# A change to a kernel

A Trainium2 kernel in raw Bass. Each change is traced through the code before it is run; then its result is given, and at the end why.

## The inputs

From the reference program:

~~~python
D_MODEL = 2048
BATCH = 1
SEQ = 512
DEPTH = 1
DEC_BATCH = 8
DEC_SEQ = 1
PAST_LEN = 512
PAGE_SIZE = 128
ATTN_HEADS = 8
ATTN_HEAD_DIM = 128
IDX_HEADS = 16
IDX_HEAD_DIM = 64
TOPK_MAX = 256
Q_BLOCK = 128
RET_HEADS = 8
RET_DK = 128
RET_DV = 128
RET_CHUNK = 128
ROPE_BASE = 10000.0
D_FF = 4 * D_MODEL
EPS = 1e-6
MIX_WIDTH = ATTN_HEADS * ATTN_HEAD_DIM + RET_HEADS * RET_DV
PROJ_SPLITS = (ATTN_HEADS * ATTN_HEAD_DIM, ATTN_HEAD_DIM, ATTN_HEAD_DIM,
               IDX_HEADS * IDX_HEAD_DIM, IDX_HEAD_DIM, IDX_HEADS,
               RET_HEADS * RET_DK, RET_HEADS * RET_DK, RET_HEADS * RET_DV, RET_HEADS * RET_DV)
PROJ_WIDTH = sum(PROJ_SPLITS)
kernel_name = 'dsa_retention_parallel_hybrid_step'
_drawn_inputs = setup_inputs
def setup_inputs(seed: int = 0) -> dict:
    key = jax.random.key(seed)
    ks = jax.random.split(key, 17)
    n_pages = PAST_LEN // PAGE_SIZE
    used = DEC_BATCH * n_pages
    n_pool = used + max(1, used // 4)
    f32 = jnp.float32
    gamma = 1.0 - jnp.exp2(-5.0 - jnp.arange(RET_HEADS, dtype=f32))
    ret_std = jnp.sqrt(1.0 / (1.0 - gamma ** 2)) * (RET_DK ** -0.5)
    page_table = jax.random.permutation(ks[6], n_pool)[:used].reshape(DEC_BATCH, n_pages).astype(jnp.int32)
    return {
        'x_prompt': jax.random.normal(ks[0], (BATCH, SEQ, D_MODEL), f32),
        'x_sample': jax.random.normal(ks[1], (DEC_BATCH, DEC_SEQ, D_MODEL), f32),
        'cache_k': jax.random.normal(ks[2], (n_pool, PAGE_SIZE, ATTN_HEAD_DIM), f32),
        'cache_v': jax.random.normal(ks[3], (n_pool, PAGE_SIZE, ATTN_HEAD_DIM), f32),
        'cache_idx_k': jax.random.normal(ks[4], (n_pool, PAGE_SIZE, IDX_HEAD_DIM), f32),
        'state_ret': jax.random.normal(ks[5], (DEC_BATCH, RET_HEADS, RET_DK, RET_DV), f32) * ret_std[None, :, None, None],
        'page_table': page_table,
        'norm1_g': 1.0 + 0.02 * jax.random.normal(ks[7], (D_MODEL,), f32),
        'w_in': jax.random.normal(ks[8], (D_MODEL, PROJ_WIDTH), f32) * (D_MODEL ** -0.5),
        'idx_k_norm_g': 1.0 + 0.02 * jax.random.normal(ks[9], (IDX_HEAD_DIM,), f32),
        'idx_k_norm_b': 0.02 * jax.random.normal(ks[10], (IDX_HEAD_DIM,), f32),
        'w_out': jax.random.normal(ks[11], (MIX_WIDTH, D_MODEL), f32) * (MIX_WIDTH ** -0.5),
        'norm2_g': 1.0 + 0.02 * jax.random.normal(ks[12], (D_MODEL,), f32),
        'w_up': jax.random.normal(ks[13], (D_MODEL, D_FF), f32) * (D_MODEL ** -0.5),
        'w_down': jax.random.normal(ks[14], (D_FF, D_MODEL), f32) * (D_FF ** -0.5),
        'final_norm_g': 1.0 + 0.02 * jax.random.normal(ks[15], (D_MODEL,), f32),
    }
def setup_inputs(seed=0):
    import zlib
    import numpy as np
    out = dict(_drawn_inputs(seed))
    spreads = {}
    factors = {'norm2_g': 3.364, 'final_norm_g': 2.733}
    for name, (base, spread) in spreads.items():
        noise = np.random.default_rng([zlib.crc32(name.encode()), seed]).standard_normal(out[name].shape)
        drawn = base * np.exp(spread * noise) if base else spread * noise
        out[name] = __import__('jax').numpy.asarray(drawn.astype(out[name].dtype))
    for name, factor in factors.items():
        out[name] = (out[name] * factor).astype(out[name].dtype)
    return out
~~~

## The kernel

This version passes the check below. Parts that the changes do not touch are left out, as marked.

~~~python
from contextlib import ExitStack, contextmanager
import concourse.bass as bass
from concourse import mybir
P = 128
D = 2048
KT = D // P
NP_, NS = 512, 8
T = NP_ + NS
HT = T // 2
QB = NP_ // P
NH = 8
IH, ID = 16, 64
TOPK = 128
PAGES = 4
CL = PAGES * P
CW = CL + 2
DFF = 4 * D
CH = 8
NCHUNK = DFF // (CH * P)
THIRDS = (0, 32, 64)
K3 = THIRDS[2] + NS
EPS = 1e-6
MASKED = -1e30
TAKEN = -3.0e38
OFF_QA, OFF_KA, OFF_VA, OFF_QI = 0, 1024, 1152, 1280
OFF_KI, OFF_QR, OFF_KR, OFF_VR, OFF_GR = 2304, 2384, 3408, 4432, 5456
KIWI = ID + IH
RING = 4
TILE_QI, TILE_QA, TILE_VA, TILE_HEAD, TILE_OUT, TILE_MLP = 2, 10, 18, 19, 51, 67
TAKEN0 = 2
UNITS = 2 * TILE_MLP + NCHUNK * (2 * CH + KT)
LAST_TILE, LAST_UNIT = TILE_MLP + 24 * (NCHUNK - 1), UNITS - 2 * CH - KT
PIECES = [(0, 1, 0, 0), (1, 1, 2, 1), (0, 2, 0, 1), (0, 3, 1, 0), (1, 2, 3, 0), (0, 4, 1, 1), (0, 5, 2, 0), (1, 3, 3, 1)]
ACT_PIECES = 3
F32, F32R, BF16, I32 = mybir.dt.float32, mybir.dt.float32r, mybir.dt.bfloat16, mybir.dt.int32
ALU = mybir.AluOpType
ACT = mybir.ActivationFunctionType
X = mybir.AxisListType.X
def unit_of(tile):
    return 2 * tile
class Chain:
    def __init__(self, eng, sem):
        self.eng, self.sem, self.n, self.at = eng, sem, 0, 0
    def __call__(self, ins):
        ins.then_inc(self.sem, 1)
        self.n += 1
        self.eng.wait_ge(self.sem, self.at + self.n)
    def mark(self, ins):
        ins.then_inc(self.sem, 1)
        self.n += 1
        return self.n
    def wait(self, n):
        self.eng.wait_ge(self.sem, self.at + n)
    @contextmanager
    def loop(self, count, per):
        at, n = self.at, self.n
        with self.eng.Fori(0, count) as i:
            self.at, self.n = at + i * per, n
            yield i
            assert self.n - n == per, f"{self.n - n} steps in a round, not {per}"
        self.at, self.n = at, n + count * per
def build(nc, x_prompt, x_sample, cache_k, cache_v, cache_idx_k, state_ret, page_table, norm1_g, w_in,
# ... lines 63 to 65 left out
    with ctx:
        BASE = 16512
        def at(name, offset, shape, dt=F32):
            return nc.alloc_sbuf_tensor_at(name, shape, dt, offset=BASE + offset)
        def sem(name):
            return ctx.enter_context(nc.semaphore(name))
        a_hi = at("a_hi", 0, [P, KT, T], F32R)
        a_lo = at("a_lo", 33280, [P, KT, T], F32R)
        w_raw = at("w_raw", 66560, [P, 2, 8, P])
        w_hi = at("w_hi", 74752, [P, RING, 8, P], F32R)
        w_lo = at("w_lo", 91136, [P, RING, 8, P], F32R)
# ... lines 77 to 80 left out
        x_in = at("x_in", M0, [P, QB, D])
# ... lines 82 to 96 left out
        vt = at("vt", R0 + 9856, [P, T])
# ... lines 98 to 107 left out
        for name, shape, dt, nbytes in (
# ... lines 109 to 112 left out
            if name == "am":
                AM_OFFSET = o - 174080
            small[name] = at(name, o, shape, dt)
            o += nbytes
        const, ones, gcol, rb, kt, vtok, vs, kit, wi, am, st, pt_i = small.values()
# ... lines 118 to 121 left out
        xs_in = at("xs_in", H0, [NS, D])
# ... lines 123 to 128 left out
        kiwi = at("kiwi", H0 + 11296, [KIWI, T])
# ... lines 130 to 132 left out
        score = at("score", H0, [P, QB - 1, NP_])
        score_s = at("score_s", H0 + 6144, [NS, CW])
# ... lines 135 to 162 left out
        G = ctx.enter_context(nc.psum_tensor("product", [P, 4, 512], F32))
        B = ctx.enter_context(nc.psum_tensor("banks", [P, 4, 512], F32))
        def pair(p, rows=P):
            return G[0:rows, 2 * p:2 * p + 2, 0:HT]
        def halves(x):
            return x.rearrange("p (a b) -> p a b", a=2)
        def one(i):
            return bass.ds(i, 1)
        def row(x, i):
            return x[:, one(i), :].rearrange("p o n -> p (o n)")
        QOFF = [0, 128, 384, 768]
        KOFF = [0, 512, 896, 1152]
        xt_dram = nc.dram_tensor("x_transposed", (P, KT, T), F32).ap()
        s_raw = [sem(f"weights_loaded_{u}") for u in range(2)]
        s_hi, s_lo, s_used = sem("weights_hi"), sem("weights_lo"), sem("weights_used")
# ... lines 178 to 191 left out
                "sample_dots", "sample_relu", "sample_weighed", "sample_scores", "sample_mask", "sample_q",
                "kpages_turned", "sample_k", "sample_qk", "mask_spread", "sample_max", "sample_exp", "sample_p",
                "own_diag", "sample_p_turned", "sample_o"))
        (s_qc, s_swap, s_rq, s_rk, s_xp, s_xd, s_nm, s_exp, s_pn, s_dh, s_rs, s_rst, s_rso, s_rv, s_vbd, s_sq,
         s_th, s_hs, s_head) = (
            sem(n) for n in (
                "head_q", "halves_swapped", "ret_q", "ret_k", "head_bank_full", "head_bank_taken", "head_max",
                "head_exp", "head_p", "decay_loaded", "state_loaded", "prompt_state_stored",
                "sample_state_stored", "ret_v", "values_diagonal", "ret_squared", "gate_tanh",
                "ret_sqrt", "head_done"))
        (s_t1h, s_t1p, s_t1, s_xb, s_n2, s_n2m, s_n2v, s_n2s, s_rb2, s_t2h, s_t2, s_b, s_nf, s_nfm, s_nfv, s_nfs, s_yt,
         s_yx, s_ye, s_out, s_rn, s_chain) = (
            sem(n) for n in (
                "mixed_hi", "mixed_lo_pool", "mixed_lo", "x_back", "sum2", "sum2_spread", "var2", "sqrt2", "rms2_ready", "h2_hi",
                "h2_lo", "hidden_ready", "sumf", "sumf_spread", "varf", "sqrtf", "y_scaled", "y_turned",
                "y_taken", "y_stored", "rmsf_ready", "vector_step"))
        s_fin = [sem("rows_scaled_vector"), sem("rows_scaled_scalar")]
        block = ctx.enter_context(nc.Block())
        @block.sync
        def _(sp):
            def load_unit(slot, n, src, cols=P):
                if not isinstance(n, int) or n >= 2:
                    sp.wait_ge(s_lo, n - 1)
                sp.dma_start(w_raw[:, slot, :, 0:cols], src.rearrange("(k p) c -> p k c", p=P)).then_inc(s_raw[slot], 16)
            def rows(w, half, col, cols=P):
                return w[half * 1024:half * 1024 + 1024, bass.ds(col, cols)]
# ... lines 218 to 228 left out
            def qi_unit(i, u):
                load_unit(u % 2, unit_of(TILE_QI) + 4 * i + u, rows(w_in, u % 2, OFF_QI + 256 * i + P * (u // 2)))
            def load_page(j, *caches):
                page = sp.value_load(pt_i[0:1, one(j)])
                for dst, cache, s in caches:
                    sp.dma_start(dst[:, one(j), :], cache[one(page), :, :].rearrange("a p d -> p a d")).then_inc(s, 16)
# ... lines 235 to 287 left out
            sp.wait_ge(s_out, 16 * (2 * QB + 1))
        @block.gpsimd
        def _(pool):
            def low(n, slot, raw, cols=P):
                pool.wait_ge(s_hi, n + 1)
                pool.wait_ge(s_raw[raw], 16 * (n // 2 + 1) if isinstance(n, int) else 0)
                nc.gpsimd.tensor_tensor(w_lo[:, slot, :, 0:cols], w_raw[:, raw, :, 0:cols],
                                        w_hi[:, slot, :, 0:cols].bitcast(F32), ALU.subtract).then_inc(s_lo, 1)
            for n in range(6):
                low(n, n % RING, n % 2, KIWI if n in (2, 3) else P)
            def low_units(first, last):
                with pool.Fori(0, (last - first) // RING) as i:
                    for u in range(RING):
                        slot, raw = (first + u) % RING, u % 2
                        pool.wait_ge(s_hi, first + 4 * i + u + 1)
                        pool.wait_ge(s_raw[raw], 16 * (2 * i + (first + u) // 2 + 1))
                        nc.gpsimd.tensor_tensor(w_lo[:, slot, :, :], w_raw[:, raw, :, :],
                                                w_hi[:, slot, :, :].bitcast(F32), ALU.subtract).then_inc(s_lo, 1)
            low_units(6, unit_of(TILE_OUT) + 4)
            for k in range(NH):
                pool.wait_ge(s_t1h, k + 1)
                nc.gpsimd.tensor_tensor(a_lo[:, k, :], mix[:, k, :], a_hi[:, k, :].bitcast(F32), ALU.subtract
                                        ).then_inc(s_t1p, 1)
            low_units(unit_of(TILE_OUT) + 4, UNITS)
        @block.tensor
        def _(pe):
            def unit(n, slot, hi, lo, out, first, last, k0=0, cols=P, ready=None, ready_at=0):
                pe.wait_ge(s_lo, n + 1)
                for k in range(8):
                    if ready is not None:
                        if ready is s_t1:
                            pe.wait_ge(*((s_t1p, k0 + k + 1) if k0 + k < NH else (s_t1, k0 + k + 1 - NH)))
                        else:
                            pe.wait_ge(ready, ready_at + k0 + k + 1)
                    for part, (w, a) in enumerate(((w_hi, hi), (w_hi, lo), (w_lo, hi))):
                        for half in range(2):
                            last_mm = nc.tensor.matmul(
                                out[:, half, :], w[:, slot, k, 0:cols], a[:, k0 + k, half * HT:(half + 1) * HT],
                                start=(first and k == 0 and part == 0), stop=(last and k == 7 and part == 2))
                return last_mm
            def tile(m, m_static, n, base_unit, cols=P, ready=None, between=None):
                out = pair(m_static % 2)[0:cols]
                if m_static >= 2:
                    pe.wait_ge(s_evac, m - 1)
                a = unit(n, base_unit % RING, a_hi, a_lo, out, True, False, 0, cols, ready)
                a.then_inc(s_used, 1)
                if between:
                    between()
                b = unit(n + 1, (base_unit + 1) % RING, a_hi, a_lo, out, False, True, 8, cols, ready)
                b.then_inc(s_used, 1)
            def turn(out, x, n):
                return nc.tensor.transpose(out, x, ident[0:n, 0:n])
            def mm(out, lhsT, rhs, start=True, stop=True):
                return nc.tensor.matmul(out, lhsT, rhs, start=start, stop=stop, skip_group_check=True)
# ... lines 342 to 353 left out
                    for r in range(4):
                        last = turn(B[:, q, r * P:(r + 1) * P], x_in[:, tb, (4 * q + r) * P:(4 * q + r + 1) * P], P)
                    last.then_inc(s_xt, 1)
            tile(0, 0, 0, 0, ready=s_a0)
            def spread_rms():
                pe.wait_ge(s_diag, 1)
                for tb in range(QB):
                    mm(B[:, 0, tb * P:(tb + 1) * P], ones[:, :], rdiag[:, tb, :])
                mm(B[:, 1, 0:NS], ones[0:NS, :], rdiag[0:NS, 4, 0:NS]).then_inc(s_rbm, 1)
            def turn_tokens(nth, src, rows_, m, b):
                pe.wait_ge(s_evac, m + 1)
                for tb in range(QB):
                    last = turn(B[:, b, tb * rows_:(tb + 1) * rows_], src[:, tb * P:(tb + 1) * P], rows_)
                last.then_inc(s_y, 1)
                turn(B[0:NS, b + 1, 0:rows_], src[:, NP_:T], rows_).then_inc(s_y, 1)
            def turn_kiwi():
                pe.wait_ge(s_rbd, 1)
                turn_tokens(1, kiwi, KIWI, 1, 0)
            def turn_index_keys():
                pe.wait_ge(s_ln, 1)
                pe.wait_ge(s_yd, 4)
                for tb in range(QB):
                    last = turn(B[:, 0, tb * P:(tb + 1) * P], ki_dup[:, tb, :], P)
                last.then_inc(s_kit, 1)
                turn(B[:, 1, 0:NS], ki_dup[0:NS, 4, :], NS)
                turn(B[:, 1, NS:2 * NS], zw[:, :, :].rearrange("b c h -> b (c h)"), NS).then_inc(s_kit, 1)
            def qi_tile(t, **kw):
                tile(TILE_QI + t, TILE_QI + t, unit_of(TILE_QI + t), unit_of(TILE_QI + t), **kw)
            tile(1, 1, 2, 2, KIWI, between=spread_rms)
            qi_tile(0, between=lambda: turn_tokens(0, kt, P, 0, 2))
            qi_tile(1, between=turn_kiwi)
            with pe.Fori(0, 2) as i:
                for u in range(2):
# ... lines 387 to 449 left out
            def turn_sample_probs():
                pe.wait_ge(s_ps, 1)
                for g in range(PAGES):
                    last = turn(B[:, 0, g * 64:(g + 1) * 64], p_s[:, g * P:(g + 1) * P], 64)
                last.then_inc(s_apt, 1)
                pe.wait_ge(s_dg, 1)
                mm(B[0:NS, 1, 0:64], fold, diag_s[:, :]).then_inc(s_apt, 1)
# ... lines 457 to 460 left out
                for g in range(PAGES):
                    mm(B[:, 0, NH * b:NH * b + NH], vpages[:, PAGES * b + g, :], pt_s[:, g, NH * b:NH * b + NH],
                       start=(g == 0), stop=(g == PAGES - 1))
            turn_tokens(2, vt, P, TILE_VA, 2)
            pe.wait_ge(s_yd, 6)
            mm(B[:, 1, 0:64], vs[:, :], pown_s[:, :]).then_inc(s_so, 1)
            with pe.Fori(0, NH) as i:
                m0, n0 = TILE_HEAD + 4 * i, unit_of(TILE_HEAD) + 8 * i
                e0 = 24 * i
                def head_tile(u, between=None):
                    tile(m0 + u, TILE_HEAD + u, n0 + 2 * u, unit_of(TILE_HEAD) + 2 * u, between=between)
                def fill(e):
                    pe.wait_ge(s_xd, e0 + TAKEN0 + max(e - 3, 0))
                    return e % 4
# ... lines 475 to 535 left out
            for n, (t, half) in enumerate(((0, 0), (1, 0), (0, 1), (1, 1))):
                if half == 0:
                    pe.wait_ge(s_evac, TILE_OUT + t - 1)
                n += unit_of(TILE_OUT)
                unit(n, n % RING, a_hi, a_lo, pair((TILE_OUT + t) % 2), half == 0, half == 1, 8 * half,
                     ready=s_t1).then_inc(s_used, 1)
            with pe.Fori(1, KT // 2) as i:
                for u in range(2):
                    tile(TILE_OUT + 2 * i + u, TILE_OUT + u, unit_of(TILE_OUT) + 4 * i + 2 * u,
                         unit_of(TILE_OUT) + 2 * u)
            def spread_squares():
                pe.wait_ge(s_n2, KT + 1)
                for half in range(2):
                    last = mm(B[:, half, 0:HT], ones[:, :], ssum[:, half * HT:(half + 1) * HT])
                last.then_inc(s_n2m, 1)
            def up(m0, n0, first=0):
                with pe.Fori(first, CH // 2) as i:
                    for u in range(2):
                        tile(m0 + 2 * i + u, TILE_MLP + u, n0 + 4 * i + 2 * u, unit_of(TILE_MLP) + 2 * u)
            def down(m0, n0, ready_at, t, u):
                pe.wait_ge(s_evac, m0 + CH + t - 1)
                unit(n0 + 16 + t, (unit_of(TILE_MLP) + u) % RING, b_hi, b_lo, pair((TILE_MLP + u) % 2), True, True,
                     ready=s_b, ready_at=ready_at).then_inc(s_used, 1)
            def turn_rows(f):
                pe.wait_ge(s_yt, f + 1)
                if f >= 2:
                    pe.wait_ge(s_ye, f - 1)
                b = 2 * (f % 2)
                for tb in range(QB):
                    turn(B[:, b, tb * P:(tb + 1) * P], yt[:, f % 2, tb * P:(tb + 1) * P], P)
                turn(B[0:NS, b + 1, 0:P], yt[:, f % 2, NP_:T], P).then_inc(s_yx, 1)
            def down_all(m0, n0, ready_at):
                with pe.Fori(0, KT // 4) as i:
                    for u in range(4):
                        down(m0, n0, ready_at, 4 * i + u, u)
            m0, n0 = TILE_MLP, unit_of(TILE_MLP)
            tile(m0, m0, n0, n0, ready=s_t2, between=spread_squares)
            tile(m0 + 1, m0 + 1, n0 + 2, n0 + 2)
            up(m0, n0, first=1)
            down_all(m0, n0, 0)
# ... lines 576 to 590 left out
            turn_rows(KT - 1)
        @block.scalar
        def _(act):
            def high(n, slot, raw, cols=P, first=False):
                act.wait_ge(s_raw[raw], 16 * (n // 2 + 1) if isinstance(n, int) else n)
                if not first:
                    act.wait_ge(s_used, n - 3)
                nc.scalar.copy(w_hi[:, slot, :, 0:cols], w_raw[:, raw, :, 0:cols]).then_inc(s_hi, 1)
            def high_at(base, four_i, u):
                act.wait_ge(s_raw[u % 2], 8 * four_i + 16 * ((base + u) // 2 + 1))
                act.wait_ge(s_used, four_i + base + u - 3)
                nc.scalar.copy(w_hi[:, (base + u) % RING, :, :], w_raw[:, u % 2, :, :]).then_inc(s_hi, 1)
            def act_fn(out, in_, fn, **kw):
                return nc.scalar.activation(out, in_, fn, **kw)
            for n, g in enumerate((norm1_g, norm2_g, final_norm_g)):
                act.dma_start(graw[16 * n:16 * n + 16, :], g.rearrange("(k p) -> k p", p=P)).then_inc(s_gr, 16)
            act.wait_ge(s_set, 1)
            for nth, tb in enumerate((4, 0, 1, 2, 3)):
                act.wait_ge(s_x[tb], 16)
                n = NS if tb == 4 else P
                for half in range(2):
                    if nth or half:
                        act.wait_ge(s_ssq, 2 * nth + half)
                    x = (xs_in[:, :] if tb == 4 else x_in[:, tb, :])[:, half * 1024:(half + 1) * 1024]
                    act_fn(G[0:n, 2:4, :].rearrange("p a b -> p (a b)"), x, ACT.Square,
                           accum_out=st[0:n, 5 * half + tb:5 * half + tb + 1]).then_inc(s_ssq, 1)
                if tb == 2:
                    high(0, 0, 0, first=True)
            act.wait_ge(s_gc, 1)
            for f in range(KT):
                if f == 2:
                    high(1, 1, 1, first=True)
                if f == KT // 2:
                    act.dma_start(xt_dram[:, 0:KT // 2, :], xr[:, 0:KT // 2, :]).then_inc(s_spill, 16)
                act.wait_ge(s_xr, 4 * (QB - 1) + f // 4 + 2)
                act_fn(a_hi[:, f, :], xr[:, f, :], ACT.Identity, scale=g1[:, f:f + 1]).then_inc(s_a0h, 1)
            high(2, 2, 0, KIWI, first=True)
            act.wait_ge(s_var, 1)
            act_fn(st[:, 10:15], st[:, 5:10], ACT.Sqrt).then_inc(s_sqrt, 1)
            high(3, 3, 1, KIWI, first=True)
            act.dma_start(cs[:, :, :], rotary).then_inc(s_rot, 16)
            for n, g in enumerate((idx_k_norm_g, idx_k_norm_b)):
                act.dma_start(lng[:, n, :], g[None, :].to_broadcast([P, ID])).then_inc(s_lng, 16)
            for n in range(4, 10):
                if n == 6:
                    act.dma_start(xt_dram[:, KT // 2:, :], xr[:, KT // 2:, :]).then_inc(s_spill, 16)
                high(n, n % RING, n % 2)
            act.wait_ge(s_yd, 2)
            act.dma_start(k_p[0].rearrange("(k p) d -> p k d", p=P), kout[:, :, :]).then_inc(s_kvo, 16)
            act.dma_start(k_s.rearrange("b o d -> (b o) d"), kout_s[:, :]).then_inc(s_kvo, 16)
# ... lines 641 to 644 left out
            act.dma_start(ik_s.rearrange("b o d -> (b o) d"), ki_dup[0:NS, 4, 0:ID]).then_inc(s_rso, 16)
            with act.Fori(0, 3) as i:
                for u in range(4):
                    high_at(unit_of(TILE_QI) + 6, 4 * i, u)
            for n in range(22, 24):
                high(n, n % RING, n % 2)
            j = 0
            for h in range(IH):
                for b in range(1, QB):
# ... lines 654 to 659 left out
            act_fn(relu_s[:, :, :], G[:, 2:4, 0:257], ACT.Relu).then_inc(s_sr, 1)
            with act.Fori(0, 4) as i:
                for u in range(4):
                    high_at(unit_of(TILE_QA) + 4, 4 * i, u)
            for b in range(NS):
                act.wait_ge(s_at, b + 1)
                if b >= 2:
# ... lines 667 to 669 left out
            act.wait_ge(s_nms, 1)
            act_fn(p_s[:, :], p_s[:, :], ACT.Exp, bias=st[0:64, 42:43], accum_out=st[0:64, 43:44]).then_inc(s_exps, 1)
            for u in range(2):
                high(unit_of(TILE_HEAD) + 2 + u, (unit_of(TILE_HEAD) + 2 + u) % RING, u)
            act.wait_ge(s_yd, 6)
            act.dma_start(v_p[0].rearrange("(k p) d -> p k d", p=P), vtok[:, :, :]).then_inc(s_kvo, 16)
            act.dma_start(v_s.rearrange("b o d -> (b o) d"), vs[:, :]).then_inc(s_kvo, 16)
            def mixed(first, last):
                for k in range(first, last):
                    nc.scalar.copy(a_hi[:, k, :], mix[:, k, :]).then_inc(s_t1h, 1)
            def act_head(i, last=False):
                base, i8 = unit_of(TILE_HEAD) + 4, 8 * i
                def swap(m, p):
                    act.wait_ge(s_used, 2 * m + 2)
                    for low, high_ in ((0, 64), (64, 0)):
                        ins = nc.scalar.copy(halves(t2[low:low + 64, :]), G[high_:high_ + 64, 2 * p:2 * p + 2, 0:HT])
                    ins.then_inc(s_swap, 1)
                high_at(base, i8, 0)
                high_at(base, i8, 1)
                for b in range(QB):
                    act.wait_ge(s_nm, 4 * i + b + 1)
                    n = slice(QOFF[b], QOFF[b] + P * (b + 1))
                    act_fn(p_h[:, n], p_h[:, n], ACT.Exp, bias=st[:, 25 + b:26 + b],
                           accum_out=st[:, 29 + b:30 + b]).then_inc(s_exp, 1)
                high_at(base, i8, 2)
                high_at(base, i8, 3)
                swap(TILE_HEAD + 1 + 4 * i, (TILE_HEAD + 1) % 2)
                high_at(base, i8, 4)
                high_at(base, i8, 5)
                act.wait_ge(s_rq, i + 1)
                swap(TILE_HEAD + 2 + 4 * i, TILE_HEAD % 2)
                high_at(base, i8, 6)
                high_at(base, i8, 7)
                act.wait_ge(s_evac, TILE_HEAD + 4 * i + 4)
                act_fn(t2[:, :], rg[:, :], ACT.Tanh, scale=0.5).then_inc(s_th, 1)
                if last:
# ... lines 706 to 722 left out
            act.dma_start(xr[:, :, :], xt_dram).then_inc(s_xb, 16)
            with act.Fori(0, KT // 2 - 1) as i:
                for u in range(4):
                    high_at(unit_of(TILE_OUT) + 4, 4 * i, u)
            first = unit_of(TILE_MLP)
            for n in range(first, first + 3):
                high(n, n % RING, n % 2)
            for k in range(KT):
                if k == 0:
                    act.wait_ge(s_used, first - 1)
                    act.wait_ge(s_evac, TILE_MLP - 1)
                elif k == 8:
                    high(first + 3, (first + 3) % RING, 1)
                elif k == KT - 1:
                    act.wait_ge(s_evac, TILE_MLP)
                act_fn(a_hi[:, k, :], xr[:, k, :], ACT.Identity, scale=g2[:, k:k + 1]).then_inc(s_t2h, 1)
            act.wait_ge(s_n2v, 1)
            act_fn(ny[:, :], nv[:, :], ACT.Sqrt).then_inc(s_n2s, 1)
            first, last_down = unit_of(TILE_MLP) + 4, UNITS - KT
            with act.Fori(0, (last_down - first) // 4) as i:
                for u in range(4):
                    high_at(first, 4 * i, u)
            def rows_of(f):
                act.wait_ge(s_yx, f + 1)
                b = 2 * (f % 2)
                nc.scalar.copy(out_t[:, :, f * P:(f + 1) * P], B[:, b, :].rearrange("p (k d) -> p k d", d=P))
                nc.scalar.copy(out_s[:, f * P:(f + 1) * P], B[0:NS, b + 1, 0:P]).then_inc(s_ye, 1)
            for t in range(KT):
                high(last_down + t, (last_down + t) % RING, t % 2)
                if t >= 5:
                    rows_of(t - 5)
            for f in range(KT - 5, KT):
# ... lines 755 to 766 left out
        def _(dve):
            v = nc.vector
            step = Chain(dve, s_chain)
            def newton(y, var, t):
                step(v.reciprocal(y, y))
                step(v.tensor_tensor(t, var, y, ALU.mult))
                step(v.tensor_tensor(t, t, y, ALU.mult))
                step(v.tensor_scalar(t, t, -0.5, 1.5, ALU.mult, ALU.add))
                step(v.tensor_tensor(y, y, t, ALU.mult))
# ... lines 776 to 804 left out
            def scaled(out, m, p, rows_=P):
                dve.wait_ge(s_used, 2 * m + 2)
                v.tensor_tensor(out, pair(p, rows_), halves(rb[0:rows_, :]), ALU.mult).then_inc(s_evac, 1)
# ... lines 808 to 813 left out
            def qi_taken(t):
                scaled(halves(qi[:, t, :]), TILE_QI + t, (TILE_QI + t) % 2)
# ... lines 816 to 825 left out
            def spread(x):
                return x.unsqueeze(2).to_broadcast([P, 5, ID])
            def per_column(x):
                return x.unsqueeze(1).to_broadcast([P, 5, ID])
# ... lines 830 to 913 left out
            dve.wait_ge(s_rso, 16)
            with step.loop(4, 4 * 4 * 2) as i:
                def take(*blocks):
                    at0 = None
                    for r in range(TOPK // 8 // 4 * 2):
                        for n, scores in enumerate(blocks):
                            m8 = st[0:scores.shape[0], (48, 56)[n]:(48, 56)[n] + 8]
                            if r:
                                step.wait(at0 + n)
                                v.tensor_copy(st[:, 65 + n:66 + n], st[:, 64:65])
                            at = step.mark(v.match_replace(scores, m8, scores, TAKEN) if r % 2 else v.max(m8, scores))
                            if n == 0:
                                first = at
                        at0 = first
                    step.wait(at)
                    v.tensor_copy(st[:, 66:67], st[:, 64:65])
                for u in range(2):
                    if u == 0:
                        take(score[:, 0, 0:2 * P], score[:, 1, 0:3 * P])
                    else:
                        take(score[:, 2, :], score_s[:, :])
                    t = 2 * i + u
                    scaled(halves(row(qa, t)), TILE_QA + t, (TILE_QA + u) % 2)
            dve.wait_ge(s_evac, TILE_VA)
# ... lines 938 to 969 left out
            def split_thirds(out, x, parts):
                hi = out[0:NS, :]
                step(v.tensor_copy(hi, x))
                for r, part in list(zip(THIRDS, parts))[1:]:
                    dst = out[r:r + NS, :]
                    last = v.tensor_copy(dst, x) if part == "hi" else v.tensor_tensor(dst, x, hi.bitcast(F32), ALU.subtract)
                return last
# ... lines 977 to 980 left out
                def full(e):
                    dve.wait_ge(s_xp, e0 + e + 1)
                    return e % 4
                def rotate(out, m, p, s_out, nth, c):
                    dve.wait_ge(s_used, 2 * m + 2)
                    dve.wait_ge(s_swap, 2 * i + nth)
                    v.scalar_tensor_tensor(out=halves(out), in0=pair(p), scalar=c, in1=halves(cs[:, 0, :]),
                                           op0=ALU.mult, op1=ALU.mult)
                    v.scalar_tensor_tensor(out=t2[:, :], in0=t2[:, :], scalar=c, in1=cs[:, 1, :],
                                           op0=ALU.mult, op1=ALU.mult).then_inc(s_evac, 1)
                    dve.wait_ge(s_evac, m + 1)
                    v.tensor_tensor(out, out, t2[:, :], ALU.add).then_inc(s_out, 1)
# ... lines 993 to 1056 left out
            def split_h2(first, last):
                for k in range(first, last):
                    dve.wait_ge(s_t2h, k + 1)
                    v.scalar_tensor_tensor(out=a_lo[:, k, :], in0=xr[:, k, :], scalar=g2[:, k:k + 1],
                                           in1=a_hi[:, k, :].bitcast(F32), op0=ALU.mult, op1=ALU.subtract
                                           ).then_inc(s_t2, 1)
            def add_out(t, u, used):
                dve.wait_ge(s_used, used)
                xt = row(xr, t)
                v.tensor_tensor(halves(xt), pair((TILE_OUT + u) % 2), halves(xt), ALU.add).then_inc(s_evac, 1)
                dve.wait_ge(s_evac, TILE_OUT + t + 1)
                step(v.tensor_tensor(sq[:, :], xt, xt, ALU.mult))
                dve.wait_ge(s_n2, t + 1)
                v.tensor_tensor(ssum[:, :], ssum[:, :], sq[:, :], ALU.add).then_inc(s_n2, 1)
# ... lines 1071 to 1084 left out
            def hidden(m0, n0):
                with step.loop(CH // 2, 4) as i:
                    for u in range(2):
                        t = 2 * i + u
                        dve.wait_ge(s_used, n0 + 4 * i + 2 * u + 2)
                        v.scalar_tensor_tensor(out=halves(u1[:, :]), in0=pair((TILE_MLP + u) % 2), scalar=0.0,
                                               in1=halves(rb[:, :]), op0=ALU.max, op1=ALU.mult).then_inc(s_evac, 1)
                        dve.wait_ge(s_evac, m0 + t + 1)
                        step(v.tensor_tensor(u2[:, :], u1[:, :], u1[:, :], ALU.mult))
                        step(v.tensor_copy(row(b_hi, t), u2[:, :]))
                        v.tensor_tensor(row(b_lo, t), u2[:, :], row(b_hi, t).bitcast(F32), ALU.subtract
                                        ).then_inc(s_b, 1)
            def add_down(n0, t, u, xt):
                dve.wait_ge(s_used, n0 + 16 + t + 1)
                v.tensor_tensor(halves(xt), pair((TILE_MLP + u) % 2), halves(xt), ALU.add).then_inc(s_evac, 1)
# ... lines 1100 to 1109 left out
                def scaled_tile():
                    if f >= 2:
                        dve.wait_ge(s_yx, f - 1)
                    v.tensor_scalar(yt[:, f % 2, :], xt, gf[:, f:f + 1], None, ALU.mult).then_inc(s_yt, 1)
# ... lines 1114 to 1140 left out
_INS = ['x_prompt', 'x_sample', 'cache_k', 'cache_v', 'cache_idx_k', 'state_ret', 'page_table', 'norm1_g', 'w_in',
        'idx_k_norm_g', 'idx_k_norm_b', 'w_out', 'norm2_g', 'w_up', 'w_down', 'final_norm_g']
_OUTS = [(1, 512, 2048), (8, 1, 2048), (1, 512, 128), (1, 512, 128), (1, 512, 64), (1, 8, 128, 128),
# ... lines 1144 to 1166 left out
def kernel(**inputs):
# ... lines 1168 to 1177 left out
    for name, a in arrays.items():
        args.append(nc.dram_tensor(name, a.shape, _mybir.dt.from_np(a.dtype), kind="ExternalInput").ap())
    for i, shape in enumerate(_OUTS):
        args.append(nc.dram_tensor(f"out_{i}_dram", shape, _mybir.dt.float32, kind="ExternalOutput").ap())
# ... lines 1182 to 1185 left out
~~~

## The check

Each version is built for the chip and then run in the instruction-level simulator with its race detector on. The run must end, and the outputs must be finite and agree with the reference within bounds. A version can fail by a data race, a semaphore race, a deadlock, NaN or inf, wrong values, a read of memory that it has not written, or a refusal by the build. The simulator fills memory that was never written with NaN and refuses most reads of bytes that still belong to an earlier tile.

## Change 1, to the kernel above

~~~diff
--- before.py
+++ after.py
@@ -192,18 +192,18 @@
                 "sample_dots", "sample_relu", "sample_weighed", "sample_scores", "sample_mask", "sample_q",
                 "kpages_turned", "sample_k", "sample_qk", "mask_spread", "sample_max", "sample_exp", "sample_p",
                 "own_diag", "sample_p_turned", "sample_o"))
-        (s_qc, s_swap, s_rq, s_rk, s_xp, s_xd, s_nm, s_exp, s_pn, s_dh, s_rs, s_rst, s_rso, s_rv, s_vbd, s_sq,
+        (s_qc, s_swap, s_rq, s_rk, s_xp, s_xd, s_nm, s_exp, s_pn, s_dh, s_rs, s_rst, s_rso, s_vbd, s_sq,
          s_th, s_hs, s_head) = (
             sem(n) for n in (
                 "head_q", "halves_swapped", "ret_q", "ret_k", "head_bank_full", "head_bank_taken", "head_max",
                 "head_exp", "head_p", "decay_loaded", "state_loaded", "prompt_state_stored",
-                "sample_state_stored", "ret_v", "values_diagonal", "ret_squared", "gate_tanh",
+                "sample_state_stored", "values_diagonal", "ret_squared", "gate_tanh",
                 "ret_sqrt", "head_done"))
-        (s_t1h, s_t1p, s_t1, s_xb, s_n2, s_n2m, s_n2v, s_n2s, s_rb2, s_t2h, s_t2, s_b, s_nf, s_nfm, s_nfv, s_nfs, s_yt,
+        (s_t1h, s_t1p, s_t1, s_xb, s_n2, s_n2m, s_n2v, s_n2s, s_t2h, s_t2, s_b, s_nf, s_nfm, s_nfv, s_nfs, s_yt,
          s_yx, s_ye, s_out, s_rn, s_chain) = (
             sem(n) for n in (
-                "mixed_hi", "mixed_lo_pool", "mixed_lo", "x_back", "sum2", "sum2_spread", "var2", "sqrt2", "rms2_ready", "h2_hi",
-                "h2_lo", "hidden_ready", "sumf", "sumf_spread", "varf", "sqrtf", "y_scaled", "y_turned",
+                "mixed_hi", "mixed_lo_pool", "mixed_lo", "x_back", "sum2", "sum2_spread", "var2", "sqrt2",
+                "h2_hi", "h2_lo", "hidden_ready", "sumf", "sumf_spread", "varf", "sqrtf", "y_scaled", "y_turned",
                 "y_taken", "y_stored", "rmsf_ready", "vector_step"))
         s_fin = [sem("rows_scaled_vector"), sem("rows_scaled_scalar")]
         block = ctx.enter_context(nc.Block())
@@ -288,21 +288,18 @@
             sp.wait_ge(s_out, 16 * (2 * QB + 1))
         @block.gpsimd
         def _(pool):
-            def low(n, slot, raw, cols=P):
-                pool.wait_ge(s_hi, n + 1)
-                pool.wait_ge(s_raw[raw], 16 * (n // 2 + 1) if isinstance(n, int) else 0)
+            def low(n, four_i=0, cols=P):
+                slot, raw = n % RING, n % 2
+                pool.wait_ge(s_hi, four_i + n + 1)
+                pool.wait_ge(s_raw[raw], 8 * four_i + 16 * (n // 2 + 1))
                 nc.gpsimd.tensor_tensor(w_lo[:, slot, :, 0:cols], w_raw[:, raw, :, 0:cols],
                                         w_hi[:, slot, :, 0:cols].bitcast(F32), ALU.subtract).then_inc(s_lo, 1)
-            for n in range(6):
-                low(n, n % RING, n % 2, KIWI if n in (2, 3) else P)
             def low_units(first, last):
                 with pool.Fori(0, (last - first) // RING) as i:
                     for u in range(RING):
-                        slot, raw = (first + u) % RING, u % 2
-                        pool.wait_ge(s_hi, first + 4 * i + u + 1)
-                        pool.wait_ge(s_raw[raw], 16 * (2 * i + (first + u) // 2 + 1))
-                        nc.gpsimd.tensor_tensor(w_lo[:, slot, :, :], w_raw[:, raw, :, :],
-                                                w_hi[:, slot, :, :].bitcast(F32), ALU.subtract).then_inc(s_lo, 1)
+                        low(first + u, 4 * i)
+            for n in range(6):
+                low(n, cols=KIWI if n in (2, 3) else P)
             low_units(6, unit_of(TILE_OUT) + 4)
             for k in range(NH):
                 pool.wait_ge(s_t1h, k + 1)
@@ -311,14 +308,11 @@
             low_units(unit_of(TILE_OUT) + 4, UNITS)
         @block.tensor
         def _(pe):
-            def unit(n, slot, hi, lo, out, first, last, k0=0, cols=P, ready=None, ready_at=0):
+            def unit(n, slot, hi, lo, out, first, last, k0=0, cols=P, ready=None):
                 pe.wait_ge(s_lo, n + 1)
                 for k in range(8):
-                    if ready is not None:
-                        if ready is s_t1:
-                            pe.wait_ge(*((s_t1p, k0 + k + 1) if k0 + k < NH else (s_t1, k0 + k + 1 - NH)))
-                        else:
-                            pe.wait_ge(ready, ready_at + k0 + k + 1)
+                    if ready:
+                        ready(k0 + k)
                     for part, (w, a) in enumerate(((w_hi, hi), (w_hi, lo), (w_lo, hi))):
                         for half in range(2):
                             last_mm = nc.tensor.matmul(
@@ -335,6 +329,15 @@
                     between()
                 b = unit(n + 1, (base_unit + 1) % RING, a_hi, a_lo, out, False, True, 8, cols, ready)
                 b.then_inc(s_used, 1)
+            def x_split(k):
+                pe.wait_ge(s_a0, k + 1)
+            def mixed_split(k):
+                if k < NH:
+                    pe.wait_ge(s_t1p, k + 1)
+                else:
+                    pe.wait_ge(s_t1, k + 1 - NH)
+            def h2_split(k):
+                pe.wait_ge(s_t2, k + 1)
             def turn(out, x, n):
                 return nc.tensor.transpose(out, x, ident[0:n, 0:n])
             def mm(out, lhsT, rhs, start=True, stop=True):
@@ -354,13 +357,13 @@
                     for r in range(4):
                         last = turn(B[:, q, r * P:(r + 1) * P], x_in[:, tb, (4 * q + r) * P:(4 * q + r + 1) * P], P)
                     last.then_inc(s_xt, 1)
-            tile(0, 0, 0, 0, ready=s_a0)
+            tile(0, 0, 0, 0, ready=x_split)
             def spread_rms():
                 pe.wait_ge(s_diag, 1)
                 for tb in range(QB):
                     mm(B[:, 0, tb * P:(tb + 1) * P], ones[:, :], rdiag[:, tb, :])
                 mm(B[:, 1, 0:NS], ones[0:NS, :], rdiag[0:NS, 4, 0:NS]).then_inc(s_rbm, 1)
-            def turn_tokens(nth, src, rows_, m, b):
+            def turn_tokens(src, rows_, m, b):
                 pe.wait_ge(s_evac, m + 1)
                 for tb in range(QB):
                     last = turn(B[:, b, tb * rows_:(tb + 1) * rows_], src[:, tb * P:(tb + 1) * P], rows_)
@@ -368,7 +371,7 @@
                 turn(B[0:NS, b + 1, 0:rows_], src[:, NP_:T], rows_).then_inc(s_y, 1)
             def turn_kiwi():
                 pe.wait_ge(s_rbd, 1)
-                turn_tokens(1, kiwi, KIWI, 1, 0)
+                turn_tokens(kiwi, KIWI, 1, 0)
             def turn_index_keys():
                 pe.wait_ge(s_ln, 1)
                 pe.wait_ge(s_yd, 4)
@@ -380,7 +383,7 @@
             def qi_tile(t, **kw):
                 tile(TILE_QI + t, TILE_QI + t, unit_of(TILE_QI + t), unit_of(TILE_QI + t), **kw)
             tile(1, 1, 2, 2, KIWI, between=spread_rms)
-            qi_tile(0, between=lambda: turn_tokens(0, kt, P, 0, 2))
+            qi_tile(0, between=lambda: turn_tokens(kt, P, 0, 2))
             qi_tile(1, between=turn_kiwi)
             with pe.Fori(0, 2) as i:
                 for u in range(2):
@@ -461,7 +464,7 @@
                 for g in range(PAGES):
                     mm(B[:, 0, NH * b:NH * b + NH], vpages[:, PAGES * b + g, :], pt_s[:, g, NH * b:NH * b + NH],
                        start=(g == 0), stop=(g == PAGES - 1))
-            turn_tokens(2, vt, P, TILE_VA, 2)
+            turn_tokens(vt, P, TILE_VA, 2)
             pe.wait_ge(s_yd, 6)
             mm(B[:, 1, 0:64], vs[:, :], pown_s[:, :]).then_inc(s_so, 1)
             with pe.Fori(0, NH) as i:
@@ -538,7 +541,7 @@
                     pe.wait_ge(s_evac, TILE_OUT + t - 1)
                 n += unit_of(TILE_OUT)
                 unit(n, n % RING, a_hi, a_lo, pair((TILE_OUT + t) % 2), half == 0, half == 1, 8 * half,
-                     ready=s_t1).then_inc(s_used, 1)
+                     ready=mixed_split).then_inc(s_used, 1)
             with pe.Fori(1, KT // 2) as i:
                 for u in range(2):
                     tile(TILE_OUT + 2 * i + u, TILE_OUT + u, unit_of(TILE_OUT) + 4 * i + 2 * u,
@@ -555,7 +558,7 @@
             def down(m0, n0, ready_at, t, u):
                 pe.wait_ge(s_evac, m0 + CH + t - 1)
                 unit(n0 + 16 + t, (unit_of(TILE_MLP) + u) % RING, b_hi, b_lo, pair((TILE_MLP + u) % 2), True, True,
-                     ready=s_b, ready_at=ready_at).then_inc(s_used, 1)
+                     ready=lambda k: pe.wait_ge(s_b, ready_at + k + 1)).then_inc(s_used, 1)
             def turn_rows(f):
                 pe.wait_ge(s_yt, f + 1)
                 if f >= 2:
@@ -569,7 +572,7 @@
                     for u in range(4):
                         down(m0, n0, ready_at, 4 * i + u, u)
             m0, n0 = TILE_MLP, unit_of(TILE_MLP)
-            tile(m0, m0, n0, n0, ready=s_t2, between=spread_squares)
+            tile(m0, m0, n0, n0, ready=h2_split, between=spread_squares)
             tile(m0 + 1, m0 + 1, n0 + 2, n0 + 2)
             up(m0, n0, first=1)
             down_all(m0, n0, 0)
@@ -591,15 +594,11 @@
             turn_rows(KT - 1)
         @block.scalar
         def _(act):
-            def high(n, slot, raw, cols=P, first=False):
-                act.wait_ge(s_raw[raw], 16 * (n // 2 + 1) if isinstance(n, int) else n)
-                if not first:
-                    act.wait_ge(s_used, n - 3)
-                nc.scalar.copy(w_hi[:, slot, :, 0:cols], w_raw[:, raw, :, 0:cols]).then_inc(s_hi, 1)
-            def high_at(base, four_i, u):
-                act.wait_ge(s_raw[u % 2], 8 * four_i + 16 * ((base + u) // 2 + 1))
-                act.wait_ge(s_used, four_i + base + u - 3)
-                nc.scalar.copy(w_hi[:, (base + u) % RING, :, :], w_raw[:, u % 2, :, :]).then_inc(s_hi, 1)
+            def high(n, four_i=0, cols=P):
+                act.wait_ge(s_raw[n % 2], 8 * four_i + 16 * (n // 2 + 1))
+                if n >= RING:
+                    act.wait_ge(s_used, four_i + n - 3)
+                nc.scalar.copy(w_hi[:, n % RING, :, 0:cols], w_raw[:, n % 2, :, 0:cols]).then_inc(s_hi, 1)
             def act_fn(out, in_, fn, **kw):
                 return nc.scalar.activation(out, in_, fn, **kw)
             for n, g in enumerate((norm1_g, norm2_g, final_norm_g)):
@@ -615,26 +614,26 @@
                     act_fn(G[0:n, 2:4, :].rearrange("p a b -> p (a b)"), x, ACT.Square,
                            accum_out=st[0:n, 5 * half + tb:5 * half + tb + 1]).then_inc(s_ssq, 1)
                 if tb == 2:
-                    high(0, 0, 0, first=True)
+                    high(0)
             act.wait_ge(s_gc, 1)
             for f in range(KT):
                 if f == 2:
-                    high(1, 1, 1, first=True)
+                    high(1)
                 if f == KT // 2:
                     act.dma_start(xt_dram[:, 0:KT // 2, :], xr[:, 0:KT // 2, :]).then_inc(s_spill, 16)
                 act.wait_ge(s_xr, 4 * (QB - 1) + f // 4 + 2)
                 act_fn(a_hi[:, f, :], xr[:, f, :], ACT.Identity, scale=g1[:, f:f + 1]).then_inc(s_a0h, 1)
-            high(2, 2, 0, KIWI, first=True)
+            high(2, cols=KIWI)
             act.wait_ge(s_var, 1)
             act_fn(st[:, 10:15], st[:, 5:10], ACT.Sqrt).then_inc(s_sqrt, 1)
-            high(3, 3, 1, KIWI, first=True)
+            high(3, cols=KIWI)
             act.dma_start(cs[:, :, :], rotary).then_inc(s_rot, 16)
             for n, g in enumerate((idx_k_norm_g, idx_k_norm_b)):
                 act.dma_start(lng[:, n, :], g[None, :].to_broadcast([P, ID])).then_inc(s_lng, 16)
             for n in range(4, 10):
                 if n == 6:
                     act.dma_start(xt_dram[:, KT // 2:, :], xr[:, KT // 2:, :]).then_inc(s_spill, 16)
-                high(n, n % RING, n % 2)
+                high(n)
             act.wait_ge(s_yd, 2)
             act.dma_start(k_p[0].rearrange("(k p) d -> p k d", p=P), kout[:, :, :]).then_inc(s_kvo, 16)
             act.dma_start(k_s.rearrange("b o d -> (b o) d"), kout_s[:, :]).then_inc(s_kvo, 16)
@@ -645,9 +644,9 @@
             act.dma_start(ik_s.rearrange("b o d -> (b o) d"), ki_dup[0:NS, 4, 0:ID]).then_inc(s_rso, 16)
             with act.Fori(0, 3) as i:
                 for u in range(4):
-                    high_at(unit_of(TILE_QI) + 6, 4 * i, u)
+                    high(unit_of(TILE_QI) + 6 + u, 4 * i)
             for n in range(22, 24):
-                high(n, n % RING, n % 2)
+                high(n)
             j = 0
             for h in range(IH):
                 for b in range(1, QB):
@@ -660,7 +659,7 @@
             act_fn(relu_s[:, :, :], G[:, 2:4, 0:257], ACT.Relu).then_inc(s_sr, 1)
             with act.Fori(0, 4) as i:
                 for u in range(4):
-                    high_at(unit_of(TILE_QA) + 4, 4 * i, u)
+                    high(unit_of(TILE_QA) + 4 + u, 4 * i)
             for b in range(NS):
                 act.wait_ge(s_at, b + 1)
                 if b >= 2:
@@ -670,7 +669,7 @@
             act.wait_ge(s_nms, 1)
             act_fn(p_s[:, :], p_s[:, :], ACT.Exp, bias=st[0:64, 42:43], accum_out=st[0:64, 43:44]).then_inc(s_exps, 1)
             for u in range(2):
-                high(unit_of(TILE_HEAD) + 2 + u, (unit_of(TILE_HEAD) + 2 + u) % RING, u)
+                high(unit_of(TILE_HEAD) + 2 + u)
             act.wait_ge(s_yd, 6)
             act.dma_start(v_p[0].rearrange("(k p) d -> p k d", p=P), vtok[:, :, :]).then_inc(s_kvo, 16)
             act.dma_start(v_s.rearrange("b o d -> (b o) d"), vs[:, :]).then_inc(s_kvo, 16)
@@ -684,22 +683,22 @@
                     for low, high_ in ((0, 64), (64, 0)):
                         ins = nc.scalar.copy(halves(t2[low:low + 64, :]), G[high_:high_ + 64, 2 * p:2 * p + 2, 0:HT])
                     ins.then_inc(s_swap, 1)
-                high_at(base, i8, 0)
-                high_at(base, i8, 1)
+                high(base, i8)
+                high(base + 1, i8)
                 for b in range(QB):
                     act.wait_ge(s_nm, 4 * i + b + 1)
                     n = slice(QOFF[b], QOFF[b] + P * (b + 1))
                     act_fn(p_h[:, n], p_h[:, n], ACT.Exp, bias=st[:, 25 + b:26 + b],
                            accum_out=st[:, 29 + b:30 + b]).then_inc(s_exp, 1)
-                high_at(base, i8, 2)
-                high_at(base, i8, 3)
+                high(base + 2, i8)
+                high(base + 3, i8)
                 swap(TILE_HEAD + 1 + 4 * i, (TILE_HEAD + 1) % 2)
-                high_at(base, i8, 4)
-                high_at(base, i8, 5)
+                high(base + 4, i8)
+                high(base + 5, i8)
                 act.wait_ge(s_rq, i + 1)
                 swap(TILE_HEAD + 2 + 4 * i, TILE_HEAD % 2)
-                high_at(base, i8, 6)
-                high_at(base, i8, 7)
+                high(base + 6, i8)
+                high(base + 7, i8)
                 act.wait_ge(s_evac, TILE_HEAD + 4 * i + 4)
                 act_fn(t2[:, :], rg[:, :], ACT.Tanh, scale=0.5).then_inc(s_th, 1)
                 if last:
@@ -723,16 +722,16 @@
             act.dma_start(xr[:, :, :], xt_dram).then_inc(s_xb, 16)
             with act.Fori(0, KT // 2 - 1) as i:
                 for u in range(4):
-                    high_at(unit_of(TILE_OUT) + 4, 4 * i, u)
+                    high(unit_of(TILE_OUT) + 4 + u, 4 * i)
             first = unit_of(TILE_MLP)
             for n in range(first, first + 3):
-                high(n, n % RING, n % 2)
+                high(n)
             for k in range(KT):
                 if k == 0:
                     act.wait_ge(s_used, first - 1)
                     act.wait_ge(s_evac, TILE_MLP - 1)
                 elif k == 8:
-                    high(first + 3, (first + 3) % RING, 1)
+                    high(first + 3)
                 elif k == KT - 1:
                     act.wait_ge(s_evac, TILE_MLP)
                 act_fn(a_hi[:, k, :], xr[:, k, :], ACT.Identity, scale=g2[:, k:k + 1]).then_inc(s_t2h, 1)
@@ -741,14 +740,14 @@
             first, last_down = unit_of(TILE_MLP) + 4, UNITS - KT
             with act.Fori(0, (last_down - first) // 4) as i:
                 for u in range(4):
-                    high_at(first, 4 * i, u)
+                    high(first + u, 4 * i)
             def rows_of(f):
                 act.wait_ge(s_yx, f + 1)
                 b = 2 * (f % 2)
                 nc.scalar.copy(out_t[:, :, f * P:(f + 1) * P], B[:, b, :].rearrange("p (k d) -> p k d", d=P))
                 nc.scalar.copy(out_s[:, f * P:(f + 1) * P], B[0:NS, b + 1, 0:P]).then_inc(s_ye, 1)
             for t in range(KT):
-                high(last_down + t, (last_down + t) % RING, t % 2)
+                high(last_down + t)
                 if t >= 5:
                     rows_of(t - 5)
             for f in range(KT - 5, KT):
@@ -914,24 +913,20 @@
             dve.wait_ge(s_rso, 16)
             with step.loop(4, 4 * 4 * 2) as i:
                 def take(*blocks):
-                    at0 = None
-                    for r in range(TOPK // 8 // 4 * 2):
-                        for n, scores in enumerate(blocks):
-                            m8 = st[0:scores.shape[0], (48, 56)[n]:(48, 56)[n] + 8]
-                            if r:
-                                step.wait(at0 + n)
-                                v.tensor_copy(st[:, 65 + n:66 + n], st[:, 64:65])
-                            at = step.mark(v.match_replace(scores, m8, scores, TAKEN) if r % 2 else v.max(m8, scores))
-                            if n == 0:
-                                first = at
-                        at0 = first
-                    step.wait(at)
+                    done = {}
+                    for r in range(TOPK // 8 // 4):
+                        for find in (True, False):
+                            for n, scores in enumerate(blocks):
+                                m8 = st[0:scores.shape[0], 48 + 8 * n:56 + 8 * n]
+                                if n in done:
+                                    step.wait(done[n])
+                                    v.tensor_copy(st[:, 65 + n:66 + n], st[:, 64:65])
+                                done[n] = step.mark(v.max(m8, scores) if find else
+                                                    v.match_replace(scores, m8, scores, TAKEN))
+                    step.wait(done[1])
                     v.tensor_copy(st[:, 66:67], st[:, 64:65])
                 for u in range(2):
-                    if u == 0:
-                        take(score[:, 0, 0:2 * P], score[:, 1, 0:3 * P])
-                    else:
-                        take(score[:, 2, :], score_s[:, :])
+                    take(*((score[:, 0, 0:2 * P], score[:, 1, 0:3 * P]), (score[:, 2, :], score_s[:, :]))[u])
                     t = 2 * i + u
                     scaled(halves(row(qa, t)), TILE_QA + t, (TILE_QA + u) % 2)
             dve.wait_ge(s_evac, TILE_VA)
~~~

### Trace

Step 1. The hunks in order.
- Semaphores: `s_rv`/"ret_v" and `s_rb2`/"rms2_ready" are dropped from two tuple unpackings.
- Pool: `low` derives slot and raw from `n` and takes `four_i`; `low_units` calls it. Touches `w_lo`, `w_hi`, `w_raw`, `s_hi`, `s_raw`, `s_lo`.
- PE: `unit` takes `ready` as a callable; `x_split`, `mixed_split`, `h2_split` and a lambda in `down` replace the semaphore arguments. Touches waits on `s_a0`, `s_t1p`, `s_t1`, `s_t2`, `s_b`.
- PE: `turn_tokens` loses `nth`, in three calls.
- ACT: `high` and `high_at` merge into `high(n, four_i=0, cols=P)`; all calls are rewritten. Touches `w_hi`, `w_raw`, `s_raw`, `s_used`, `s_hi`.
- DVE: `take` is rewritten around a dict `done`. Touches `score`, `score_s`, `st` columns 48..66 and the chain semaphore.

Step 2. Do the unpackings still match? First tuple: 19 targets become 18. The names are 7 on the first line ("head_q" to "head_max"), 5 on the next, 4 on the third ("sample_state_stored", "values_diagonal", "ret_squared", "gate_tanh") and 2 last: 18. In order, `s_rso` gets "sample_state_stored" and `s_vbd` gets "values_diagonal". Second tuple: 8 targets to `s_n2s`, then `s_t2h, s_t2, s_b, s_nf, s_nfm, s_nfv, s_nfs, s_yt` (8), then `s_yx, s_ye, s_out, s_rn, s_chain` (5): 21. Names are 8, 9 and 4: 21. `s_t2h` gets "h2_hi" and `s_chain` gets "vector_step". Both counts agree.

Step 3. Does any instruction still use a dropped name? No printed wait or increment mentions `s_rv` or `s_rb2`. `output_and_decay` and `values_and_scores` are partly left out, so a use there cannot be settled and is not assumed.

Step 4. Pool, static units 0 to 5. `low(n, cols=KIWI if n in (2, 3) else P)` gives slot `n % 4` and raw `n % 2`, waiting `s_hi >= n+1` and `s_raw >= 16*(n//2+1)`. For n=3: slot 3, raw 1, `s_hi >= 4`, `s_raw[1] >= 32`, as before. For n=5: slot 1, raw 1, `s_raw[1] >= 48`, as before.

Step 5. Pool loops. The old raw was `u % 2`, the new one is `(first + u) % 2`; could parity differ? `first` is 6, then `unit_of(51)+4 = 106`, both even. With `four_i = 4*i`, `8 * four_i` is 32i, equal to the old `16 * 2 * i`. Trip i=0, u=0: n=6, slot 2, raw 0, `s_hi >= 7`, `s_raw[0] >= 64`. Middle, i=12, u=3: unit 57, slot (9)%4=1, raw 1, `s_hi >= 58`, `s_raw[1] >= 384+80 = 464 = 16*29`, correct for unit 57. Last, i=24, u=3: unit 105, `s_hi >= 106`. The second loop covers (390-106)/4 = 71 trips, ending at unit 389. Order on the queue, operands and increments are unchanged.

Step 6. PE `unit`. A function is truthy, so `if ready:` calls it for every k. `tile` passes `ready` positionally after `cols`, at the tenth parameter, which it still is. `x_split` is defined before `tile(0, 0, 0, 0, ready=x_split)` runs. First half k=0: `s_a0 >= 1`; second half, k0=8, k=7: `s_a0 >= 16`. The old expression with `ready_at=0` gives the same.

Step 7. `mixed_split`: k=0 waits `s_t1p >= 1`, k=7 waits `s_t1p >= 8`, k=8 waits `s_t1 >= 1`, k=15 waits `s_t1 >= 8`. The removed conditional had exactly these values, and the four out-projection units still pass k0 as `8 * half`. `h2_split` runs `s_t2 >= 1` to 16 over the first MLP tile.

Step 8. `down`: might the lambda bind a later `ready_at`? It is called inside the `unit` call in the same `down` invocation, and `ready_at` is that invocation's parameter. k runs 0..7 with k0=0, giving `s_b >= ready_at+1` to `ready_at+8`. The former waits stay in place ahead of each matmul group, so `b_hi` and `b_lo` reads remain ordered behind the DVE increments.

Step 9. `turn_tokens(src, rows_, m, b)`: the printed body uses no `nth`. The calls pass (`kt`, 128, 0, 2), (`kiwi`, 80, 1, 0) and (`vt`, 128, 18, 2), each in the right place. Banks and `s_y` increments are the same.

Step 10. ACT, static units. The old `first=True` was given for units 0, 1, 2, 3, and `n >= RING` skips precisely those. Unit 4 waits `s_used >= 1`, so slot 0 is free of unit 0. Units 2 and 3 keep `cols=KIWI`. Explicit raw arguments: 40+u used `u`, parity agrees; `first + 3` is 137, raw 1, agrees; `last_down` is 374, even, so `t % 2` agrees.

Step 11. ACT loops. The old raw was `u % 2` with bases 10, 24, 42, 106 and 138, all even. Base 42, i=3, u=5: old raw 1, slot 47%4=3, `s_raw[1] >= 192+16*24 = 576`, `s_used >= 24+44 = 68`. The new `high(47, 24)` gives raw 1, slot 3, 192+384 = 576 and 24+44 = 68. The true unit is 71: 16*(35+1) = 576 and 71-3 = 68, consistent. Last MLP trip, i=58, u=3: unit 138+3+232 = 373, `s_used >= 370`, both versions.

Step 12. Might a left-out line still call `high_at`? The printed calls cover 0-9, 10-21, 22-23, 24-39, 40-41, then 64 in the eight heads (42-105), 106-133, 134-137, 138-373 and 374-389. That is all 390 units with none left over for another call. The tail of `act_head` is left out and its own eight calls are all printed.

Step 13. DVE `take`, counts. The old loop had 128//8//4*2 = 8 passes, even ones `v.max`, odd ones `match_replace`. The new one has 4 rounds times `find` True then False: the same eight, block 0 then block 1 in each. Marks per take: 16; two takes give 32, equal to `4 * 4 * 2`, so the loop assertion holds.

Step 14. Does the same-engine read-after-write through `m8` stay waited? DVE needs a semaphore for it, as the Trainium skill's VectorE page says of its DRAIN. Starting at mark N: block 0 `max` is N+1, block 1 `max` N+2. Then `match_replace` of block 0 waits `done[0] = N+1`, block 1 waits `done[1] = N+2`. Old values were `at0+0 = N+1` and `at0+1 = N+2`. Round 1's `max` waits N+3 and N+4, the replacements it reads. The last pass waits N+13 and N+14, then the tail waits `done[1] = N+16`, the old `at`. Each filler `tensor_copy` remains after its wait.

Step 15. Could two blocks now share an m8 region? n=0 gives 48:56 and n=1 gives 56:64, the old starts. The call `take(*((...), (...))[u])` indexes before the star unpacks: u=0 gives `score[:, 0, 0:256]` and `score[:, 1, 0:384]`; u=1 gives `score[:, 2, :]` and `score_s[:, :]`. Operands are identical.

Step 16. Weighing. Every printed instruction keeps its operands, order, waits and increments. The riskiest new access is the derived raw buffer in `high` and `low`, closed by the even bases at every loop. The remaining doubt is a left-out use of a dropped semaphore, which no printed line shows. The forecast is that the version passes.

Verdict before the run: it passes the check (chance of passing: 95 in 100).

### Result

The version passed the check.

## Why change 1 passed

A near version failed with a data race:

~~~text
PsumBankConflict: PSUM bank conflict (core 0): PE WRITE(product) and the earlier Activation WRITE(product) both use PSUM bank 2, partitions 0-31, and nothing orders them: the earlier instruction is Activation instruction #33 and engine PE is only synchronized with Activation instructions through #31.
Prior Instruction I-6153 : ACT Activation wait:S[squares_summed]>=9 out=[dt.float32@product_set+1024:[[2048, 128], [1, 1024]], dt.float32@st_91_set+8:[[88, 128], [1, 1]]] in=[dt.float32@x_in_57_set+7168:[[8192, 128], [1, 1024]], 0, 1, 0] func=ActivationFunctionType.Square  update:S[squares_summed]++1
[cut]
~~~

From that version to this one:

~~~diff
--- before.py
+++ after.py
@@ -604,29 +604,25 @@
             for n, g in enumerate((norm1_g, norm2_g, final_norm_g)):
                 act.dma_start(graw[16 * n:16 * n + 16, :], g.rearrange("(k p) -> k p", p=P)).then_inc(s_gr, 16)
-            def squares(nth, tb):
+            act.wait_ge(s_set, 1)
+            for nth, tb in enumerate((4, 0, 1, 2, 3)):
                 act.wait_ge(s_x[tb], 16)
-                n = NS if tb == QB else P
+                n = NS if tb == 4 else P
                 for half in range(2):
                     if nth or half:
                         act.wait_ge(s_ssq, 2 * nth + half)
-                    x = (xs_in[:, :] if tb == QB else x_in[:, tb, :])[:, half * 1024:(half + 1) * 1024]
+                    x = (xs_in[:, :] if tb == 4 else x_in[:, tb, :])[:, half * 1024:(half + 1) * 1024]
                     act_fn(G[0:n, 2:4, :].rearrange("p a b -> p (a b)"), x, ACT.Square,
                            accum_out=st[0:n, 5 * half + tb:5 * half + tb + 1]).then_inc(s_ssq, 1)
-            act.wait_ge(s_set, 1)
-            squares(0, QB)
-            for tb in range(QB - 1):
-                squares(tb + 1, tb)
-            high(0)
+                if tb == 2:
+                    high(0)
             act.wait_ge(s_gc, 1)
             for f in range(KT):
                 if f == 2:
                     high(1)
-                if f == 12:
-                    high(2, cols=KIWI)
-                if f == 14:
+                if f == KT // 2:
                     act.dma_start(xt_dram[:, 0:KT // 2, :], xr[:, 0:KT // 2, :]).then_inc(s_spill, 16)
                 act.wait_ge(s_xr, 4 * (QB - 1) + f // 4 + 2)
                 act_fn(a_hi[:, f, :], xr[:, f, :], ACT.Identity, scale=g1[:, f:f + 1]).then_inc(s_a0h, 1)
-            squares(QB, QB - 1)
+            high(2, cols=KIWI)
             act.wait_ge(s_var, 1)
             act_fn(st[:, 10:15], st[:, 5:10], ACT.Sqrt).then_inc(s_sqrt, 1)
@@ -688,5 +684,5 @@
                         ins = nc.scalar.copy(halves(t2[low:low + 64, :]), G[high_:high_ + 64, 2 * p:2 * p + 2, 0:HT])
                     ins.then_inc(s_swap, 1)
-                high(base + 0, i8)
+                high(base, i8)
                 high(base + 1, i8)
                 for b in range(QB):
~~~

Change 1 keeps the program. In every `high` and `low` call the derived slot, raw buffer and thresholds equal the old ones (bases 6, 10, 24, 42, 106 and 138 are even), and `take` waits for the same marks.

The near version shows what call order protects. The named Square waits `squares_summed >= 9` and reads `x_in` at 7168 = 3*2048 + 1024: tb 3, second half. It writes banks 2 and 3 through `G[0:n, 2:4, :]`. The PE write is cut; likely it is the first matmul of `tile(1, 1, 2, 2, KIWI, between=spread_rms)`. It writes `pair(1)` and has no `s_evac` wait because `m_static` is 1.

Its own wait that leads to ACT is `s_lo >= 3`, which Pool gives after `s_hi >= 3`, which `high(2, cols=KIWI)` gives. The near version issued that copy at `f == 12` and the last `squares(QB, QB - 1)` after the loop. Counting the ACT instructions with their DMAs, that copy is #26, the Identity of `f == 15` is #31 and the Square is #33. PE's knowledge through #31 therefore comes not from the copy but probably from tile 0's wait `s_a0 >= 16`, whose increments are in left-out lines. Neither link reaches the Square. Here all Squares precede `high(2, cols=KIWI)` on the ACT queue, which the PSUM page calls strict FIFO.

The deciding rule is in the message (same bank and partitions, nothing orders them). The PSUM page agrees, per bank and quadrant.

On a chip. No chip run of this version is shown, and a pass in the simulator leaves that open.

The trace in hindsight. The forecast was right. Steps 10 to 12 decided the weight-split part, with steps 14 and 15 for `take`. Step 3 rested on left-out lines; the pass settles that doubt, since the kernel built without `s_rv` and `s_rb2`. Step 12 also inferred from the unit count, all 390 covered, that no left-out `high_at` call remains, and the run agrees. The trace did not examine how the position of `high(2, cols=KIWI)` orders the Squares before tile 1. The change leaves that position alone, so nothing in the verdict depended on it.

To carry over. When helper calls that raise a semaphore are merged or moved, check each call's derived slot, buffer and threshold, and also which earlier accesses on that queue the increment orders for a later writer of the same PSUM bank, as `high(2, cols=KIWI)` does here for the Squares.
